# A change to a kernel

A Trainium2 kernel in Tile. Each change is traced through the code before it is run; then its result is given, and at the end why.

## The inputs

From the reference program:

~~~python
D_MODEL = 1024
BATCH = 1
SEQ = 512
DEPTH = 1
HEAD_DIM = 64
N_HEADS_A = 8
N_HEADS_B = 8
DIL_PATTERNS = ((128, 1), (512, 4), (2048, 16))
BAND_BLOCK = 128
ROT_DIM = HEAD_DIM // 4
ROPE_THETA = 500000.0
NSA_GROUPS = 2
NSA_HPG = N_HEADS_B // NSA_GROUPS
CMP_LEN = 32
CMP_STRIDE = 16
CMP_HIDDEN = 4 * HEAD_DIM
SLC_BLOCK = 64
SLC_TOPK = 16
WIN = 512
Q_CHUNK = 128
D_FF = 2816
CONV_W = 3
ALPHA = (2 * DEPTH) ** 0.25
BETA = (8 * DEPTH) ** -0.25
LN_EPS = 1e-5
NEG = -1e30
MIX_WIDTH = (N_HEADS_A + N_HEADS_B) * HEAD_DIM
IN_SPLITS = (N_HEADS_A * HEAD_DIM,) * 3 + (N_HEADS_B * HEAD_DIM,) + (NSA_GROUPS * HEAD_DIM,) * 6 + (N_HEADS_B * 3,)
IN_WIDTH = sum(IN_SPLITS)
kernel_name = 'hybrid_dilated_nsa_convffn'
_first_inputs = setup_inputs
_narrow_inputs = setup_inputs
~~~

The reference program's inputs, by name, type and shape:

~~~text
x: float32 [1, 512, 1024]
c: float32 [1, 1024]
w_ada: float32 [1, 1024, 6144]
b_ada: float32 [1, 6144]
w_in: float32 [1, 1024, 2840]
pe_cmp: float32 [1, 32, 64]
w_ck1: float32 [1, 2048, 256]
w_ck2: float32 [1, 256, 64]
w_cv1: float32 [1, 2048, 256]
w_cv2: float32 [1, 256, 64]
w_o: float32 [1, 1024, 1024]
ln1_g: float32 [1, 1024]
ln1_b: float32 [1, 1024]
w_up: float32 [1, 1024, 5632]
conv_w: float32 [1, 3, 2816]
conv_b: float32 [1, 2816]
w_down: float32 [1, 2816, 1024]
ln2_g: float32 [1, 1024]
ln2_b: float32 [1, 1024]
~~~

## The kernel

This version passes the check below. Parts that the changes do not touch are left out, as marked.

~~~python
import math
from contextlib import ExitStack
import numpy as np
import concourse.bass as bass
import concourse.tile as tile
from concourse import mybir
F32 = mybir.dt.float32
F32R = mybir.dt.float32r
PSUM = bass.MemoryType.PSUM
ALU = mybir.AluOpType
AF = mybir.ActivationFunctionType
S, D, HD, FF = 512, 1024, 64, 2816
NT = S // 128
KD = D // 128
KF = FF // 128
ALPHA = 2.0 ** 0.25
EPS = 1e-5
BIG = 1e30
def in_columns():
# ... lines 20 to 37 stand in the diff
    m['ccol'] = c_(f('c').reshape(KD, 128).T)
    w_ada = f('w_ada')[0].reshape(D, 6, D)
    m['ada_col'] = c_(np.stack([w_ada[:, s].T.reshape(KD, 128, D) for s in (1, 0)], 1))
    m['ada_row'] = c_(np.stack([k_tiles(w_ada[:, s]) for s in (2, 5, 4, 3)], 0))
    b_ada = f('b_ada')[0].reshape(6, KD, 128)
# ... lines 43 to 58 stand in the diff
    m['w_o'] = c_(np.stack([w_o[r] for r in rows_b + rows_a], 0))
    w_up = f('w_up')[0].reshape(KD, 128, 2, KF, 128)
    m['w_up'] = c_(w_up.transpose(3, 2, 1, 0, 4))
    cw = np.concatenate([f('conv_w')[0], f('conv_b')], 0)
    m['conv'] = c_(cw.reshape(4, KF, 128).transpose(2, 1, 0))
    m['w_down'] = c_(k_tiles(f('w_down')[0]))
    for n in ('ln1_g', 'ln1_b', 'ln2_g', 'ln2_b'):
        m[n] = c_(f(n))
    m.update(constants())
    return m
def constants():
    f4 = np.float32
    m = {'ident': np.eye(128, dtype=f4)}
    inv = (1.0 / (np.float32(500000.0) ** (np.arange(0, 16, 2, dtype=f4) / f4(16)))).astype(f4)
    ang = np.arange(S, dtype=f4)[:, None] * inv[None, :]
    cos, sin = np.cos(ang).astype(f4), np.sin(ang).astype(f4)
    cs = np.stack([np.concatenate([cos, cos], 1), np.concatenate([-sin, sin], 1)], 0)
    m['rope'] = np.ascontiguousarray(cs.reshape(2, NT, 128, 16).transpose(2, 0, 1, 3))
    dist = np.arange(128)[:, None] + 384 - np.arange(512)[None, :]
    mult = ((dist >= 0) & (dist <= 128)).astype(int) + ((dist >= 0) & (dist % 4 == 0)) + ((dist >= 0) & (dist % 16 == 0))
    mk = np.full((128, 2, 512), BIG, f4)
    mk[:, 0][mult > 0] = (-np.log(mult[mult > 0].astype(np.float64))).astype(f4)
    mk[:, 1][dist >= 0] = 0.0
    m['masks'] = mk
    t = np.arange(S).reshape(NT, 128).T
# ... lines 84 to 93 stand in the diff
    V, A, P, T = nc.vector, nc.scalar, nc.gpsimd, nc.tensor
    cst = ctx.enter_context(tc.tile_pool(name="cst", bufs=1))
    sb = ctx.enter_context(tc.tile_pool(name="sb", bufs=1))
    ps = ctx.enter_context(tc.tile_pool(name="ps", bufs=2, space=PSUM))
# ... lines 98 to 106 stand in the diff
        return slot('q4', 4, list(shape), dt, name)
    def row4(name):
        return slot('row', 2, [128, 1024], F32, name)
    def wraw(shape=(128, 1024)):
        return slot('wr', 3, list(shape), F32, 'wraw')
    def whl(shape=(128, 1024)):
        return slot('wh', 2, list(shape), F32R, 'whi'), slot('wl', 2, list(shape), F32R, 'wlo')
    def wk(name):
        return slot('wk', 4, [128, 512], F32, name)
    def pk(name):
        return slot('p', 3, [128, 512], F32, name)
    def bank(tag, name=None, shape=(128, 512)):
        return ps.tile(list(shape), F32, name=name or tag, tag=tag)
    def f(x):
        return x.bitcast(F32)
    def load(dst, src):
        nc.sync.dma_start(dst, src)
    def bcast(src_row, n):
        return bass.AP(tensor=src_row.tensor, offset=src_row.offset, ap=[[0, 128], [1, n]])
    def const(name, shape):
        t = cst.tile(list(shape), F32, name=name)
        load(t, a[name])
        return t
    def dump(name, t):
        if name in dbg:
            load(dbg[name], t)
    def split(raw, hi, lo, lo_engine=V):
        A.activation(hi, raw, AF.Copy)
        lo_engine.tensor_sub(lo, raw, f(hi))
    def mm3(o_, sh, sl, mh, ml, start, stop):
        T.matmul(o_, sh, mh, start=start, stop=False)
        T.matmul(o_, sh, ml, start=False, stop=False)
        T.matmul(o_, sl, mh, start=False, stop=stop)
    c1 = [pk('c1') for _ in range(2)]
    for h in range(2):
        load(c1[h][0:1, :], a['crow'][:, 512 * h:512 * h + 512])
    ccol = const('ccol', [128, KD])
    ident = const('ident', [128, 128])
    xt = []
    for t in range(NT):
        xt.append(q4('x'))
        load(xt[t], a['x'][128 * t:128 * t + 128, :])
    bcol = const('b_col', [128, 4, KD])
    nhalf = cst.tile([128, 1], F32, name='nhalf')
    V.memset(nhalf, -0.5)
    ones = cst.tile([128, 128], F32, name='ones')
    V.memset(ones, 1.0)
    crow = row4('crow')
    for h in range(2):
        pr = bank('tr', 'cb')
        T.matmul(pr, ones[0:1, :], c1[h][0:1, :], start=True, stop=True)
# ... lines 158 to 183 stand in the diff
            V.scalar_tensor_tensor(mod[:, s, j:j + 1], part[:, 0:1], part[:, 1:2], bcol[:, s, j:j + 1],
# ... lines 185 to 228 stand in the diff
        eng.tensor_mul(tmp[:, 1, :, :, 0:8], y[:, :, :, 8:16], st[:, :, :, 0:8].to_broadcast([128, 2, n, 8]))
        eng.tensor_mul(tmp[:, 1, :, :, 8:16], y[:, :, :, 0:8], st[:, :, :, 8:16].to_broadcast([128, 2, n, 8]))
        eng.tensor_add(y[:, :, :, 0:16], tmp[:, 0], tmp[:, 1])
    def product(w, ts, banks):
        wh, wl = w
        for t in range(NT):
            tk = slice(128 * t, 128 * t + 128)
            o_ = banks[t // 2][:, 256 * (t % 2):256 * (t % 2) + 256]
            for i, k in enumerate(ts):
                mm3(o_, uh[k][:, tk], ul[k][:, tk], wh[:, i, :], wl[:, i, :],
                    k == 0 and t % 2 == 0, k == KD - 1 and t % 2 == 1)
    def quad(i):
        banks = [bank('acc', 'quad') for _ in range(2)]
        for ts in (range(0, 4), range(4, 8)):
            w = wraw((128, 4, 256))
            load(w, a['w_quad'][i][:, ts[0]:ts[0] + 4, :])
            wh, wl = whl((128, 4, 256))
            split(w, wh, wl, P)
            product((wh, wl), ts, banks)
        return banks
    def evac_quad(banks, n, scale, eng):
        ys = []
        for b in range(2):
            src = banks[b].rearrange("p (t h d) -> p t h d", t=2, d=64)
            y = wk('yq').rearrange("p (t h d) -> p t h d", t=2, d=64)
            if n > 0:
                A.activation(y[:, :, 0:n], src[:, :, 0:n], AF.Copy, scale=-0.125)
            if n < 4:
                A.activation(y[:, :, n:4], src[:, :, n:4], AF.Copy)
            rotate(y, b, eng)
            ys.append(y)
        return ys
    def transposed(ys, p, tag='tr'):
        pt = bank(tag, 'qT')
        for t in range(NT):
            T.transpose(pt[:, 128 * t:128 * t + 128],
                        ys[t // 2][:, t % 2, 2 * p:2 * p + 2, :].rearrange("p h d -> p (h d)"), ident)
        return pt
    def q_stack(pt):
        e, o = t2('qe'), t2('qo')
        A.activation(e[0:64], pt[0:64], AF.Copy)
        A.activation(o[64:128], pt[64:128], AF.Copy)
        V.tensor_sub(e[64:128], pt[0:64], f(e[0:64]))
        V.tensor_sub(o[0:64], pt[64:128], f(o[64:128]))
        return e, o
    def k_stack(pt):
        res = []
        for b in (0, 64):
            c0 = 64 - b
            hh, ll = t2('khh'), t2('kll')
            A.activation(hh[b:b + 64], pt[b:b + 64], AF.Copy)
            A.activation(hh[c0:c0 + 64], pt[b:b + 64], AF.Copy)
            V.tensor_sub(ll[b:b + 64], pt[b:b + 64], f(hh[b:b + 64]))
            V.tensor_copy(ll[c0:c0 + 64], f(ll[b:b + 64]))
# ... lines 283 to 289 stand in the diff
        A.activation(d4[:, :, 0:4:3, :], s4, AF.Copy)
        V.tensor_sub(d4[:, :, 1, :], s4[:, :, 0, :], f(d4[:, :, 0, :]))
        V.tensor_sub(d4[:, :, 2, :], s4[:, :, 1, :], f(d4[:, :, 3, :]))
    def blocks_of(src, pe):
        res = []
        for q in range(4):
            raw = wk('braw')[:, 0:248].rearrange("p (l g n) -> p l g n", l=4, g=2)
            st = bs('bst', F32R, (128, 4, 124))
            for g in range(2):
                for par in range(2):
                    s_ = src[64 * g:64 * g + 64].rearrange("p (n l two) -> p two l n", l=8, two=2)
                    l0 = 4 * q
                    nb = l0 // 8
                    s_ = s_[:, par, l0 % 8:l0 % 8 + 4, nb:nb + 31]
                    pp = pe[64 * g:64 * g + 64].rearrange("p (l two) -> p two l", two=2)[:, par, l0:l0 + 4]
                    V.tensor_add(raw[64 * par:64 * par + 64, :, g, :], s_,
                                 pp.unsqueeze(2).to_broadcast([64, 4, 31]))
            raw2 = raw.rearrange("p l g n -> p l (g n)")
            V.tensor_copy(st[:, :, 0:62], raw2)
            V.tensor_sub(st[:, :, 62:124], raw2, f(st[:, :, 0:62]))
            res.append(st)
        return res
    def hidden(src, pe, w1):
        bl = blocks_of(src, pe)
        acc = bank('acc', 'hid')
        for q in range(4):
            w = wraw((128, 4, 256))
            load(w, a[w1][q])
            wh, wl = whl((128, 4, 256))
            split(w, wh, wl, P)
            for l in range(4):
                st = bl[q][:, l, :]
                T.matmul(acc[0:124, 0:256], st, wh[:, l, :], start=(q == 0 and l == 0), stop=False)
# ... lines 323 to 329 stand in the diff
        A.activation(x_, pt[:, 0:124], AF.Copy)
        z = wk('gz')[:, 0:124]
        V.tensor_mul(z, x_, x_)
        V.tensor_scalar(z, z, 0.044715, 1.0, op0=ALU.mult, op1=ALU.add)
        V.tensor_mul(z, z, x_)
        V.tensor_scalar_max(z, z, -50.0)
        A.activation(z, z, AF.Exp, scale=-2.0 * math.sqrt(2.0 / math.pi))
        V.tensor_scalar_add(z, z, 1.0)
# ... lines 338 to 428 stand in the diff
        V.tensor_tensor(p3, sp3, cmask[:, t, :].unsqueeze(1).to_broadcast([128, 8, 32]), op=ALU.add)
        V.tensor_reduce(m_[:, 0:8], p3, axis=mybir.AxisListType.X, op=ALU.min)
        V.tensor_tensor(p3, p3, m_[:, 0:8].unsqueeze(2).to_broadcast([128, 8, 32]), op=ALU.subtract)
        A.activation(p, p, AF.Exp, scale=-1.0)
        V.tensor_reduce(m_[:, 8:16], p3, axis=mybir.AxisListType.X, op=ALU.add)
        V.reciprocal(m_[:, 16:24], m_[:, 8:16])
        V.scalar_tensor_tensor(m_[:, 24:32], m_[:, 16:24], cvalid[:, t:t + 1], gates[:, t, 0:24:3],
                               op0=ALU.mult, op1=ALU.mult)
        P.tensor_mul(p3, p3, m_[:, 24:32].unsqueeze(2).to_broadcast([128, 8, 32]))
        pt = bank('tr', 'pcT')
# ... lines 439 to 449 stand in the diff
            ph = q4('pTh', F32R, (128, 4, 256))
            pl = q4('pTl', F32R, (128, 4, 256))
            for b in range(2):
                i = 2 * pr + b
                n = 128 * (i + 1)
                sp = bank('s', 'sp')
                qi = q[:, 128 * i:128 * i + 128]
                T.matmul(sp[:, 0:n], qi, hh[:, 0:n], start=True, stop=False)
                T.matmul(sp[:, 0:n], qi, ll[:, 0:n], start=False, stop=True)
                p = pk('p')
                m_ = cst.tile([128, 4], F32, name='sa_', tag='sa_', bufs=8)
                V.tensor_tensor_reduce(p[:, 0:n], sp[:, 0:n], masks[:, mask0 + 512 - n:mask0 + 512], 1.0, 3e38,
                                       op0=ALU.add, op1=ALU.min, accum_out=m_[:, 0:1])
                A.activation(p[:, 0:n], p[:, 0:n], AF.Exp, bias=m_[:, 0:1], scale=-1.0, accum_out=m_[:, 1:2])
                V.reciprocal(m_[:, 2:3], m_[:, 1:2])
                if gate is None:
                    P.tensor_scalar(p[:, 0:n], p[:, 0:n], m_[:, 2:3], 1.0, op0=ALU.mult, op1=ALU.mult)
                else:
                    P.tensor_scalar(p[:, 0:n], p[:, 0:n], m_[:, 2:3], gates[:, i, gate:gate + 1],
                                    op0=ALU.mult, op1=ALU.mult)
                pt = bank('tr', 'pT')
                for j in range(i + 1):
                    T.transpose(pt[:, 128 * j:128 * j + 128], p[:, 128 * j:128 * j + 128], ident)
                pt3 = pt[:, 0:n].rearrange("p (j q) -> p j q", q=128)
                dh = ph[:, 0:i + 1, 128 * b:128 * b + 128]
                A.activation(dh, pt3, AF.Copy)
                V.tensor_sub(pl[:, 0:i + 1, 128 * b:128 * b + 128], pt3, f(dh))
            top = 2 * pr + 1
            for j in range(top + 1):
                o0 = 128 if j == top else 0
                o_ = pv[:, 256 * pr + o0:256 * pr + 256]
# ... lines 481 to 532 stand in the diff
            load(w, a['ada_row'][s, k])
            if k == 0:
# ... lines 535 to 551 stand in the diff
        for h in range(2):
# ... lines 553 to 575 stand in the diff
    for k in range(KD):
        w = wraw()
        load(w, a['w_o'][k])
        P.tensor_mul(w, w, g1)
        tk_ = bs if k < 2 else t2
        hl = [[tk_('woh') for _ in range(2)], [tk_('wol') for _ in range(2)]]
        for h in range(2):
            split(w[:, 512 * h:512 * h + 512], hl[0][h], hl[1][h], V)
        wo.append(hl)
    def row_of(name):
        r = row4(name)
        load(r, bcast(a[name], D))
        return r
    g1r, b1r = row_of('ln1_g'), row_of('ln1_b')
    uh2 = [u2k('u2h') for _ in range(KD)]
    ul2 = [u2k('u2l') for _ in range(KD)]
    x1 = []
    def residual_norm(src, accs_, g_, b_):
        for h in range(2):
            hs = slice(512 * h, 512 * h + 512)
            V.scalar_tensor_tensor(src[:, hs], src[:, hs], ALPHA, accs_[h], op0=ALU.mult, op1=ALU.add)
        ag = stats(src)
        for i in range(len(g_)):
            w = D // len(g_)
            hs = slice(w * i, w * i + w)
            V.scalar_tensor_tensor(src[:, hs], src[:, hs], ag[:, 0:1], g_[i], op0=ALU.subtract, op1=ALU.mult)
            V.scalar_tensor_tensor(src[:, hs], src[:, hs], ag[:, 3:4], b_[i], op0=ALU.mult, op1=ALU.add)
    for t in range(NT):
        ac = [bank('acc' if t % 2 == 0 else 'pv', 'wo') for _ in range(2)]
        tk = slice(128 * t, 128 * t + 128)
# ... lines 606 to 612 left out
        ag = stats(xr)
# ... lines 614 to 617 left out
        for h in range(2):
            pt = bank('tr', 'x1T')
            y = wk('u2y')
            for j in range(4):
                T.transpose(pt[:, 128 * j:128 * j + 128], xh[h][:, 128 * j:128 * j + 128], ident)
            for j in range(4):
                jj = 4 * h + j
                c = slice(128 * j, 128 * j + 128)
                A.activation(y[:, c], pt[:, c], AF.Identity, bias=mod[:, 3, jj:jj + 1], scale=mod[:, 2, jj:jj + 1])
                A.activation(uh2[jj][:, tk], y[:, c], AF.Copy)
                V.tensor_sub(ul2[jj][:, tk], y[:, c], f(uh2[jj][:, tk]))
    dump('x1', x1[3])
    dump('u2', f(uh2[5]))
    conv = const('conv', [128, KF, 4])
    hh_, hl_ = [], []
    def up_weights(fi, gv):
        w = wraw((128, 8, 128))
        load(w, a['w_up'][fi, gv])
        wh, wl = whl((128, 8, 128))
        split(w, wh, wl, V)
        return wh, wl
    def up_mm(ps_, w, c0, c1):
        for k in range(KD):
            mm3(ps_[:, c0:c1], w[0][:, k, :], w[1][:, k, :], uh2[k][:, c0:c1], ul2[k][:, c0:c1],
                k == 0, k == KD - 1)
    def activate(fi, pg, pv):
        c = pk('cv')
        A.activation(c, pg, AF.Identity, bias=conv[:, fi, 3:4], scale=conv[:, fi, 2:3])
        V.scalar_tensor_tensor(c[:, 1:512], pg[:, 0:511], conv[:, fi, 1:2], c[:, 1:512], op0=ALU.mult, op1=ALU.add)
# ... lines 647 to 656 stand in the diff
        pg, pv = bank(tg, 'pg'), bank(tg, 'pvv')
        for ps_, gv in ((pg, 0), (pv, 1)):
            w = up_weights(fi, gv)
            if fi == 0:
                up_mm(ps_, w, 0, 384)
                up_mm(ps_, w, 384, 512)
# ... lines 663 to 674 stand in the diff
    g2r, b2r = halves('ln2_g'), halves('ln2_b')
    dacc = [[bank(tg, 'd') for _ in range(2)] for tg in ('acc', 's', 'pv', 'tr')]
    NL = 4
    def down_weights(k, hi, lo):
        w = wraw()
        load(w, a['w_down'][k])
        P.tensor_mul(w, w, g2)
        return w
    for k in range(KF - NL):
        w = down_weights(k, None, None)
        wh, wl = whl()
        split(w, wh, wl, V)
        for t in range(NT):
            tk = slice(128 * t, 128 * t + 128)
            for h in range(2):
                hs = slice(512 * h, 512 * h + 512)
                mm3(dacc[t][h], hh_[k][:, tk], hl_[k][:, tk], wh[:, hs], wl[:, hs], k == 0, False)
    tail = []
    for k in range(KF - NL, KF):
        w = down_weights(k, None, None)
        hl = [[u2k('dh') for _ in range(2)], [u2k('dl') for _ in range(2)]]
        for h in range(2):
            split(w[:, 512 * h:512 * h + 512], hl[0][h], hl[1][h], V)
        tail.append(hl)
    for t in range(NT):
        tk = slice(128 * t, 128 * t + 128)
# ... lines 701 to 717 left out
~~~

## The check

Each version is built for the chip and then run in the instruction-level simulator with its race detector on. The run must end, and the outputs must be finite and agree with the reference within bounds. A version can fail by a data race, a semaphore race, a deadlock, NaN or inf, wrong values, a read of memory that it has not written, or a refusal by the build. The simulator fills memory that was never written with NaN and refuses most reads of bytes that still belong to an earlier tile. Tile gives a tile its slot at its first write; tiles of one tag take their slots in the order in which the code first writes them, while other ready work may be reordered; a deadlock over slots is found when the kernel is built. The race detector takes semaphore waits and drains, with what follows from them, as order. Queue order serves between TensorE's matmuls and transposes, except in the row-tile case below; on another engine it does not order a compute instruction's write after an earlier compute instruction's read, whatever the distance. It also counts as data races, when nothing orders them, two engines on one PSUM bank and 32-partition quadrant, reads included; two matmuls from different row tiles of one tiling mode into one bank and quadrant; and two Pool instructions in which different Q7 cores both read or both write the same 16 partitions, the cores being counted from each operand's start partition. A wait on an engine's compute instruction covers its earlier compute instructions. Most reads of SBUF or PSUM bytes last written under another tensor's name are refused, padding included.

## Change 1, to the kernel above

~~~diff
--- before.py
+++ after.py
@@ -20,18 +20,19 @@
     qa, ka, va, qb, kc, vc, ksl, vsl, kw, vw, gl = (0, 512, 1024, 1536, 2048, 2176, 2304, 2432, 2560, 2688, 2816)
     def heads(base, *hs):
         return np.concatenate([base + 64 * h + np.arange(64) for h in hs])
-    first = np.concatenate([heads(ksl, 0, 1), heads(kw, 0, 1), heads(qb, 0, 4, 1, 5), heads(vsl, 0, 1), heads(vw, 0, 1)])
-    comp = np.concatenate([heads(kc, 0, 1), heads(vc, 0, 1), gl + np.arange(24)])
-    quads = [heads(qb, 2, 6, 3, 7), heads(va, 0, 1, 2, 3), heads(va, 4, 5, 6, 7)]
+    first = np.concatenate([heads(ksl, 0, 1), heads(kw, 0, 1), heads(qb, 0, 4, 1, 5),
+                            heads(kc, 0, 1), heads(vc, 0, 1), gl + np.arange(24)])
+    quads = [np.concatenate([heads(vsl, 0, 1), heads(vw, 0, 1)]), heads(qb, 2, 6, 3, 7),
+             heads(va, 0, 1, 2, 3), heads(va, 4, 5, 6, 7)]
     quads += [np.concatenate([heads(qa, 2 * j, 2 * j + 1), heads(ka, 2 * j, 2 * j + 1)]) for j in range(4)]
-    return first, comp, quads
+    return first, quads
 def k_tiles(w):
     return w.reshape(-1, 128, w.shape[-1])
 def layout(inp):
     f = lambda n: np.asarray(inp[n])
     c_ = np.ascontiguousarray
     w_in = f('w_in')[0]
-    first, comp, quads = in_columns()
+    first, quads = in_columns()
     m = {}
     m['x'] = c_(f('x')[0])
     m['crow'] = c_(f('c'))
@@ -43,16 +44,17 @@
     m['b_col'] = c_(np.stack([b_ada[s].T for s in (1, 0, 4, 3)], 1))
     m['b_row'] = c_(f('b_ada')[0].reshape(6, D)[[2, 5]])
     m['w_first'] = c_(k_tiles(w_in[:, first]))
-    m['w_comp'] = c_(k_tiles(w_in[:, comp]).transpose(1, 0, 2))
     m['w_quad'] = c_(np.stack([k_tiles(w_in[:, q]).transpose(1, 0, 2) for q in quads], 0))
     pe = f('pe_cmp')[0]
     for n, p_ in (('ck', 'k'), ('cv', 'v')):
         w1 = f('w_' + n + '1')[0].reshape(4, 4, 128, 256)
         m[p_ + '_w1'] = c_(w1.transpose(0, 2, 1, 3))
-    m['pe'] = c_(np.tile(pe.T, (2, 1)))
     w2k = f('w_ck2')[0]
-    m['w2'] = c_(np.concatenate([k_tiles(w).transpose(1, 0, 2).reshape(128, -1)
-                                 for w in (np.concatenate([w2k, w2k], 1), f('w_cv2')[0])], 1))
+    w2 = [k_tiles(w).transpose(1, 0, 2).reshape(128, -1) for w in (np.concatenate([w2k, w2k], 1), f('w_cv2')[0])]
+    fold = np.zeros((128, 62), np.float32)
+    fold[np.arange(62), np.arange(62)] = 1.0
+    fold[62 + np.arange(62), np.arange(62)] = 1.0
+    m['cmp_in'] = c_(np.concatenate(w2 + [np.tile(pe.T, (2, 1)), fold], 1))
     w_o = f('w_o')[0]
     rows_b = [512 + np.concatenate([64 * h + np.arange(64), 64 * (h + 4) + np.arange(64)]) for h in range(4)]
     rows_a = [128 * j + np.arange(128) for j in range(4)]
@@ -84,10 +86,6 @@
     n = np.arange(32)
     m['cmask'] = np.where((16 * n + 31 <= t[:, :, None]) & (n < 31), f4(0.0), f4(BIG)).astype(f4)
     m['cvalid'] = (t >= 31).astype(f4)
-    fold = np.zeros((124, 62), f4)
-    fold[np.arange(62), np.arange(62)] = 1.0
-    fold[62 + np.arange(62), np.arange(62)] = 1.0
-    m['fold'] = fold
     return m
 def body(ctx, tc, nc, a, out, dbg=None):
     dbg = dbg or {}
@@ -98,9 +96,11 @@
     def slot(tag, bufs, shape, dt=F32, name=None):
         return sb.tile(shape, dt, name=name or tag, tag=tag, bufs=bufs)
     def t2(name, dt=F32R, shape=(128, 512)):
-        return slot('t2', 42, list(shape), dt, name)
+        return slot('t2', 26, list(shape), dt, name)
     def bs(name, dt=F32R, shape=(128, 512)):
-        return slot('bs', 10, list(shape), dt, name)
+        return slot('bs', 8, list(shape), dt, name)
+    def to(name, dt=F32R):
+        return slot('o', 16, [128, 512], dt, name)
     def u2k(name, dt=F32R):
         return slot('u2', 16, [128, 512], dt, name)
     def q4(name, dt=F32, shape=(128, 1024)):
@@ -158,26 +158,29 @@
         A.activation(crow[:, 512 * h:512 * h + 512], pr, AF.Silu)
     A.activation(ccol, ccol, AF.Silu)
     def rstd_of(st):
-        ag = cst.tile([128, 4], F32, name='ag', tag='ag', bufs=6)
+        ag = cst.tile([128, 4], F32, name='ag', tag='ag', bufs=4)
         V.bn_aggr(ag[:, 0:2], st)
         V.tensor_scalar_add(ag[:, 2:3], ag[:, 1:2], EPS)
         P.tensor_tensor(ag[:, 3:4], ag[:, 2:3], nhalf, op=ALU.pow)
         return ag
     def stats(src):
-        st = cst.tile([128, 2, 6], F32, name='bn', tag='bn', bufs=6)
+        st = cst.tile([128, 2, 6], F32, name='bn', tag='bn', bufs=4)
         for h in range(2):
             V.bn_stats(st[:, h, :], src[:, 512 * h:512 * h + 512])
         return rstd_of(st)
+    def normalize(dst, src, ag):
+        nb = cst.tile([128, 1], F32, name='nb', tag='nb', bufs=4)
+        V.scalar_tensor_tensor(nb, ag[:, 0:1], -1.0, ag[:, 3:4], op0=ALU.mult, op1=ALU.mult)
+        A.activation(dst, src, AF.Identity, bias=nb, scale=ag[:, 3:4])
     for t in range(NT):
-        ag = stats(xt[t])
-        V.tensor_scalar(xt[t], xt[t], ag[:, 0:1], ag[:, 3:4], op0=ALU.subtract, op1=ALU.mult)
+        normalize(xt[t], xt[t], stats(xt[t]))
     mod = cst.tile([128, 4, KD], F32, name='mod')
     def ada_cols(j):
         for s in range(2):
             part = cst.tile([128, 2], F32, name='part', tag='part', bufs=4)
             for h in range(2):
                 hs = slice(512 * h, 512 * h + 512)
-                w = t2('ada', F32)
+                w = to('ada', F32)
                 load(w, a['ada_col'][j, s][:, hs])
                 V.tensor_tensor_reduce(w, w, crow[:, hs], 1.0, 0.0, op0=ALU.mult, op1=ALU.add,
                                        accum_out=part[:, h:h + 1])
@@ -185,44 +188,55 @@
                                    op0=ALU.add, op1=ALU.add)
         V.tensor_scalar_add(mod[:, 0, j:j + 1], mod[:, 0, j:j + 1], 1.0)
     uh, ul = [], []
-    accs = [[bank(tg, 'first') for _ in range(2)] for tg in ('acc', 's', 'pv')]
+    xT = []
     for j in range(KD):
-        ada_cols(j)
-        w = wraw((128, 768))
-        load(w, a['w_first'][j])
-        wh, wl = whl((128, 768))
-        split(w, wh, wl, P)
         pt = bank('tr', 'xT')
         for t in range(NT):
             T.transpose(pt[:, 128 * t:128 * t + 128], xt[t][:, 128 * j:128 * j + 128], ident)
-        y = t2('xTs', F32)
-        A.activation(y, pt, AF.Copy)
+        xT.append(t2('xTs', F32))
+        if j % 2 == 0:
+            A.activation(xT[j], pt, AF.Copy)
+        else:
+            V.tensor_copy(xT[j], pt)
+    accs = [[bank(tg, 'first') for _ in range(2)] for tg in ('acc', 's')]
+    cacc = [bank('pv', 'comp'), bank('pv', 'comp'), bank('tr', 'comp'), bank('tr', 'comp')]
+    NC1 = 512 + 280
+    for j in range(KD):
+        ada_cols(j)
+        w = wraw((128, NC1))
+        load(w, a['w_first'][j])
+        wh, wl = whl((128, NC1))
+        split(w, wh, wl, P)
+        y = xT[j]
         V.tensor_scalar(y, y, mod[:, 0, j:j + 1], mod[:, 1, j:j + 1], op0=ALU.mult, op1=ALU.add)
         h_, l_ = u2k('uh'), u2k('ul')
         split(y, h_, l_, V)
         uh.append(h_)
         ul.append(l_)
-        for i in range(3):
+        for i in range(2):
             cs = slice(256 * i, 256 * i + 256)
             for t in range(NT):
                 tk = slice(128 * t, 128 * t + 128)
                 o_ = accs[i][t // 2][:, 256 * (t % 2):256 * (t % 2) + 256]
                 mm3(o_, h_[:, tk], l_[:, tk], wh[:, cs], wl[:, cs], j == 0 and t % 2 == 0, j == KD - 1 and t % 2 == 1)
+        for t in range(NT):
+            tk = slice(128 * t, 128 * t + 128)
+            mm3(cacc[t][:, 0:280], h_[:, tk], l_[:, tk], wh[:, 512:], wl[:, 512:], j == 0, j == KD - 1)
     dump('u', f(uh[3]))
     rope = const('rope', [128, 2, NT, 16])
     masks = row4('masks')
     load(masks, a['masks'].rearrange("p a s -> p (a s)"))
     cmask = const('cmask', [128, NT, 32])
     cvalid = const('cvalid', [128, NT])
-    foldm = const('fold', [124, 62])
-    pe = const('pe', [128, 32])
-    w2t = t2('w2', F32)
-    load(w2t[:, 0:384], a['w2'])
-    kw2 = w2t[:, 0:256].rearrange("p (c m) -> p c m", c=2)
-    vw2 = w2t[:, 256:384].rearrange("p (c m) -> p c m", c=2)
+    cin = t2('cin', F32)
+    load(cin[:, 0:478], a['cmp_in'])
+    kw2 = cin[:, 0:256].rearrange("p (c m) -> p c m", c=2)
+    vw2 = cin[:, 256:384].rearrange("p (c m) -> p c m", c=2)
+    pe = cin[:, 384:416]
+    foldm = cin[0:124, 416:478]
     def rotate(y, b, eng):
         n = y.shape[2]
-        tmp = pk('rt')[:, 0:64 * n].rearrange("p (a t h d) -> p a t h d", a=2, t=2, d=16)
+        tmp = wk('rt')[:, 0:64 * n].rearrange("p (a t h d) -> p a t h d", a=2, t=2, d=16)
         ct = rope[:, 0, 2 * b:2 * b + 2, :].unsqueeze(2).to_broadcast([128, 2, n, 16])
         st = rope[:, 1, 2 * b:2 * b + 2, :].unsqueeze(2)
         eng.tensor_mul(tmp[:, 0], y[:, :, :, 0:16], ct)
@@ -283,7 +297,6 @@
             res.append((hh, ll))
         return res
     gates = cst.tile([128, NT, 24], F32, name='gates')
-    vb = []
     def v_split(dst, src, n):
         s4 = src.rearrange("p (n e d) -> p n e d", e=2, d=64)
         d4 = dst.rearrange("p (n s d) -> p n s d", s=4, d=64)
@@ -323,7 +336,7 @@
                 T.matmul(acc[0:124, 0:256], st, wl[:, l, :], start=False, stop=(q == 3 and l == 3))
         hs = wk('hs')
         A.activation(hs[0:124, 0:256], acc[0:124, 0:256], AF.Copy)
-        pt = bank('tr', 'hT')
+        pt = bank('acc', 'hT')
         for c_ in range(2):
             T.matmul(pt[:, 62 * c_:62 * c_ + 62], hs[0:124, 128 * c_:128 * c_ + 128], foldm, start=True, stop=True)
         x_ = wk('gx')[:, 0:124]
@@ -338,91 +351,79 @@
         V.reciprocal(z, z)
         return x_, z
     yk = evac_quad(accs[0], 0, 1.0, V)
-    kb = [k_stack(transposed(yk, p)) for p in range(2)]
     yq = evac_quad(accs[1], 4, -0.125, P)
-    qb = [q_stack(transposed(yq, p)) for p in range(2)]
-    vb = []
-    for b in range(2):
-        v_ = [t2('vb'), t2('vb')]
-        for t in range(2):
-            v_split(v_[t], accs[2][b][:, 256 * t:256 * t + 256], 2)
-        vb += v_
-    cacc = [bank('acc', 'comp'), bank('acc', 'comp'), bank('pv', 'comp'), bank('pv', 'comp')]
-    for k0 in (0, 3, 6):
-        n = min(k0 + 3, KD) - k0
-        w = wraw((128, 3, 280))
-        load(w[:, 0:n, :], a['w_comp'][:, k0:k0 + n, :])
-        wh, wl = whl((128, 3, 280))
-        split(w[:, 0:n, :], wh[:, 0:n, :], wl[:, 0:n, :], P)
-        for t in range(NT):
-            tk = slice(128 * t, 128 * t + 128)
-            for k in range(n):
-                kk = k0 + k
-                mm3(cacc[t][:, 0:280], uh[kk][:, tk], ul[kk][:, tk], wh[:, k, :], wl[:, k, :], kk == 0, kk == KD - 1)
     for t in range(NT):
         V.tensor_scalar_max(gates[:, t, :], cacc[t][:, 256:280], -80.0)
     A.activation(gates, gates, AF.Exp, scale=-1.0)
     V.tensor_scalar_add(gates, gates, 1.0)
     V.reciprocal(gates, gates)
     yc = []
-    for b in range(2):
-        y = wk('yc').rearrange("p (t h d) -> p t h d", t=2, d=64)
+    for b in (1, 0):
+        y = q4('yc', F32, (128, 2, 4, 64))
         for t in range(2):
             A.activation(y[:, t], cacc[2 * b + t][:, 0:256].rearrange("p (h d) -> p h d", d=64), AF.Copy)
         rotate(y[:, :, 0:2, :], b, P)
-        yc.append(y)
-    kc_r, vc_t = bs('kcr', F32), bs('vct', F32)
-    for p, dst in ((0, kc_r), (1, vc_t)):
-        A.activation(dst, transposed(yc, p), AF.Copy)
-    yq = evac_quad(quad(0), 4, -0.125, P)
-    qb += [q_stack(transposed(yq, p)) for p in range(2)]
-    kx, kz = hidden(kc_r, pe, 'k_w1')
-    V.tensor_mul(kz, kz, kx)
-    kcp = bank('tr', 'kcp')
-    for c_ in range(2):
-        T.matmul(kcp[:, 0:62], kw2[:, c_, :], kz[:, 62 * c_:62 * c_ + 62], start=c_ == 0, stop=c_ == 1)
+        yc.insert(0, y)
+    kb = [k_stack(transposed(yk, 0, 'tr'))]
+    qb = [q_stack(transposed(yq, 0, 's'))]
+    kb.append(k_stack(transposed(yk, 1, 'tr')))
+    qb.append(q_stack(transposed(yq, 1, 's')))
+    kc_r, vc_t = [bs('kcr', F32), bs('vct', F32)]
+    A.activation(kc_r, transposed(yc, 0, 'pv'), AF.Copy)
+    A.activation(vc_t, transposed(yc, 1, 'pv'), AF.Copy)
+    vb = []
+    def vb_product():
+        banks = quad(0)
+        for t in range(NT):
+            vb.append(t2('vb'))
+            v_split(vb[t], banks[t // 2][:, 256 * (t % 2):256 * (t % 2) + 256], 2)
     kch = cst.tile([128, 2, 32], F32R, name='kch')
     kcl = cst.tile([128, 2, 32], F32R, name='kcl')
-    V.memset(f(kch), 0.0)
-    V.memset(f(kcl), 0.0)
-    kc3 = kcp[:, 0:62].rearrange("p (g n) -> p g n", g=2)
-    A.activation(kch[:, :, 0:31], kc3, AF.Copy)
-    V.tensor_sub(kcl[:, :, 0:31], kc3, f(kch[:, :, 0:31]))
-    vx, vz = hidden(vc_t, pe, 'v_w1')
-    gd = wk('gd')
-    P.memset(gd, 0.0)
-    gd5 = gd.rearrange("p (c g r n) -> p c g r n", c=2, g=2, r=4)
-    vx4 = vx.rearrange("p (c g n) -> p c g n", c=2, g=2)
-    vz4 = vz.rearrange("p (c g n) -> p c g n", c=2, g=2)
-    for c_ in range(2):
-        for r in range(4):
-            V.tensor_mul(gd5[:, c_, :, r, 0:31], vx4[:, c_], vz4[:, c_])
-    vcp = bank('tr', 'vcp')
-    for g in range(2):
+    def comp_keys(src):
+        kx, kz = hidden(src, pe, 'k_w1')
+        V.tensor_mul(kz, kz, kx)
+        kcp = bank('acc', 'kcp')
         for c_ in range(2):
-            T.matmul(vcp[:, 64 * g:64 * g + 64], gd5[:, c_, g].rearrange("p r n -> p (r n)"), vw2[:, c_, :],
-                     start=c_ == 0, stop=c_ == 1)
-    vpad = [bs('vpad', F32R) for _ in range(2)]
-    for g in range(2):
-        V.memset(f(vpad[g]), 0.0)
-        hi, lo = (0, 64) if g == 0 else (64, 0)
-        for r in range(4):
-            rr = slice(32 * r, 32 * r + 32)
-            A.activation(vpad[g][rr, 128 * r + hi:128 * r + hi + 64], vcp[rr, 64 * g:64 * g + 64], AF.Copy)
-            V.tensor_sub(vpad[g][rr, 128 * r + lo:128 * r + lo + 64], vcp[rr, 64 * g:64 * g + 64],
-                         f(vpad[g][rr, 128 * r + hi:128 * r + hi + 64]))
-    def small(n=8):
-        return cst.tile([128, 32], F32, name='sm_', tag='sm_', bufs=2)
-    pch = [bs('pch') for _ in range(2)]
-    pcl = [bs('pcl') for _ in range(2)]
+            T.matmul(kcp[:, 0:62], kw2[:, c_, :], kz[:, 62 * c_:62 * c_ + 62], start=c_ == 0, stop=c_ == 1)
+        V.memset(f(kch), 0.0)
+        V.memset(f(kcl), 0.0)
+        kc3 = kcp[:, 0:62].rearrange("p (g n) -> p g n", g=2)
+        A.activation(kch[:, :, 0:31], kc3, AF.Copy)
+        V.tensor_sub(kcl[:, :, 0:31], kc3, f(kch[:, :, 0:31]))
+    def comp_values(src):
+        vx, vz = hidden(src, pe, 'v_w1')
+        gd = wk('gd')
+        P.memset(gd, 0.0)
+        gd5 = gd.rearrange("p (c g r n) -> p c g r n", c=2, g=2, r=4)
+        vx4 = vx.rearrange("p (c g n) -> p c g n", c=2, g=2)
+        vz4 = vz.rearrange("p (c g n) -> p c g n", c=2, g=2)
+        for c_ in range(2):
+            for r in range(4):
+                V.tensor_mul(gd5[:, c_, :, r, 0:31], vx4[:, c_], vz4[:, c_])
+        vcp = bank('acc', 'vcp')
+        for g in range(2):
+            for c_ in range(2):
+                T.matmul(vcp[:, 64 * g:64 * g + 64], gd5[:, c_, g].rearrange("p r n -> p (r n)"), vw2[:, c_, :],
+                         start=c_ == 0, stop=c_ == 1)
+        vp = cst.tile([128, 2, 128], F32R, name='vp')
+        for g in range(2):
+            hi, lo = (0, 64) if g == 0 else (64, 0)
+            src = vcp[:, 64 * g:64 * g + 64]
+            A.activation(vp[:, g, hi:hi + 64], src, AF.Copy)
+            V.tensor_sub(vp[:, g, lo:lo + 64], src, f(vp[:, g, hi:hi + 64]))
+        return vp
+    pc = {}
     def cmp_tile(t):
+        if t == 0:
+            pc['h'] = [bs('pch') for _ in range(2)]
+            pc['l'] = [bs('pcl') for _ in range(2)]
         sp = bank('s', 'sc')
         for h in range(8):
             g = h // 4
             q = qb[h % 4][g][:, 128 * t:128 * t + 128]
             T.matmul(sp[:, 32 * h:32 * h + 32], q, kch[:, g, :], start=True, stop=False)
             T.matmul(sp[:, 32 * h:32 * h + 32], q, kcl[:, g, :], start=False, stop=True)
-        m_ = small()
+        m_ = cst.tile([128, 32], F32, name='sm_', tag='sm_', bufs=2)
         p = pk('pc')[:, 0:256]
         p3 = p.rearrange("p (h n) -> p h n", h=8)
         sp3 = sp[:, 0:256].rearrange("p (h n) -> p h n", h=8)
@@ -439,11 +440,9 @@
         for g in range(2):
             T.transpose(pt[:, 128 * g:128 * g + 128], p[:, 128 * g:128 * g + 128], ident)
         for g in range(2):
-            A.activation(pch[g][:, 128 * t:128 * t + 128], pt[:, 128 * g:128 * g + 128], AF.Copy)
-            V.tensor_sub(pcl[g][:, 128 * t:128 * t + 128], pt[:, 128 * g:128 * g + 128],
-                         f(pch[g][:, 128 * t:128 * t + 128]))
-    for t in range(NT):
-        cmp_tile(t)
+            c = slice(128 * t, 128 * t + 128)
+            A.activation(pc['h'][g][:, c], pt[:, 128 * g:128 * g + 128], AF.Copy)
+            V.tensor_sub(pc['l'][g][:, c], pt[:, 128 * g:128 * g + 128], f(pc['h'][g][:, c]))
     def attend(pv, q, kk, vsel, mask0, gate, first, last):
         hh, ll = kk
         for pr in range(2):
@@ -481,52 +480,61 @@
                 T.matmul(o_, vsel(j), ph[:, j, o0:256], start=(first and pr == 0 and j == 0), stop=False)
                 T.matmul(o_, vsel(j), pl[:, j, o0:256], start=False, stop=(last and pr == 1 and j == top))
     oh, ol = [None] * 8, [None] * 8
-    def fold_side(y, pv, e):
-        tmp = wk('ft')
+    ypair = [None] * 8
+    def fold_side(idx, pv, e):
+        if e == 0:
+            ypair[idx] = slot('y', 2, [128, 512], F32, 'y')
+        y = ypair[idx]
+        tmp = pk('ft')
         mn, ot = (0, 64) if e == 0 else (64, 0)
         A.activation(tmp[mn:mn + 64], pv[ot:ot + 64], AF.Copy)
         V.tensor_add(y[mn:mn + 64], pv[mn:mn + 64], tmp[mn:mn + 64])
-    def finish_pair(idx, y):
-        oh[idx], ol[idx] = t2('oh'), t2('ol')
-        V.tensor_copy(oh[idx], y)
-        P.tensor_sub(ol[idx], y, f(oh[idx]))
-    def nsa_pair(h):
-        y = t2('y', F32)
-        for e in range(2):
+        if e == 1:
+            oh[idx], ol[idx] = to('oh'), to('ol')
+            V.tensor_copy(oh[idx], y)
+            P.tensor_sub(ol[idx], y, f(oh[idx]))
+    def nsa(h, e, typ, pv=None):
+        if typ == 0:
             pv = bank('pv', 'pvb')
-            hd = h + 4 * e
-            for typ in range(2):
-                def vsel(j, typ=typ, e=e):
-                    c0 = 256 * typ + 128 * e
-                    return vb[j][:, c0:c0 + 128]
-                attend(pv, qb[h][e], kb[typ][e], vsel, 512, 3 * hd + 1 + typ, typ == 0, False)
-            vp = vpad[e][:, 128 * h:128 * h + 128]
-            T.matmul(pv, vp, pch[e], start=False, stop=False)
-            T.matmul(pv, vp, pcl[e], start=False, stop=True)
-            fold_side(y, pv, e)
-        finish_pair(h, y)
+        def vsel(j):
+            c0 = 256 * typ + 128 * e
+            return vb[j][:, c0:c0 + 128]
+        attend(pv, qb[h][e], kb[typ][e], vsel, 512, 3 * (h + 4 * e) + 1 + typ, typ == 0, False)
+        return pv
+    def nsa_end(h, e, pv):
+        r = slice(32 * h, 32 * h + 32)
+        T.matmul(pv, vpad[r, e, :], pc['h'][e][r], start=False, stop=False)
+        T.matmul(pv, vpad[r, e, :], pc['l'][e][r], start=False, stop=True)
+        fold_side(h, pv, e)
+    def nsa_head(h, e):
+        pv = nsa(h, e, 0)
+        late()
+        nsa(h, e, 1, pv)
+        late()
+        nsa_end(h, e, pv)
     va_t = [[None] * 2 for _ in range(NT)]
     def va_product(half):
-        banks = quad(1 + half)
+        banks = quad(2 + half)
         for t in range(NT):
             va_t[t][half] = t2('va')
             v_split(va_t[t][half], banks[t // 2][:, 256 * (t % 2):256 * (t % 2) + 256], 2)
     qa, ka = {}, {}
+    held = {}
     def a_product(j):
-        ys = evac_quad(quad(3 + j), 2, -0.125, P)
-        qa[j] = q_stack(transposed(ys, 0))
-        ka[j] = k_stack(transposed(ys, 1))
-    def a_pair(j):
-        y = t2('y', F32)
-        for e in range(2):
-            pv = bank('pv', 'pva')
-            def vsel(jj, e=e):
-                c0 = 256 * (j % 2) + 128 * e
-                return va_t[jj][j // 2][:, c0:c0 + 128]
-            attend(pv, qa[j][e], ka[j][e], vsel, 0, None, True, True)
-            fold_side(y, pv, e)
-        finish_pair(4 + j, y)
-    def ada_sum(s):
+        held[j] = evac_quad(quad(4 + j), 2, -0.125, P)
+    def a_stacks(j):
+        ys = held.pop(j)
+        qa[j] = q_stack(transposed(ys, 0, 'acc'))
+        ka[j] = k_stack(transposed(ys, 1, 'acc'))
+    def a_head(j, e):
+        pv = bank('pv', 'pva')
+        def vsel(jj):
+            c0 = 256 * (j % 2) + 128 * e
+            return va_t[jj][j // 2][:, c0:c0 + 128]
+        attend(pv, qa[j][e], ka[j][e], vsel, 0, None, True, True)
+        late()
+        fold_side(4 + j, pv, e)
+    def ada_sum(s, res):
         acc = row4('arow')
         for k in range(KD):
             w = wraw()
@@ -535,17 +543,25 @@
                 V.tensor_scalar(acc, w, ccol[:, 0:1], None, op0=ALU.mult)
             else:
                 V.scalar_tensor_tensor(acc, w, ccol[:, k:k + 1], acc, op0=ALU.mult, op1=ALU.add)
-        return acc
+            if k < KD - 1:
+                yield
+        res.append(acc)
     def ada_late_cols():
         for i, s in ((2, 2), (3, 3)):
-            acc = ada_sum(s)
+            res = []
+            yield from ada_sum(s, res)
+            acc = res[0]
             pr = bank('s', 'gc')
             for j in range(KD):
                 T.matmul(pr[:, j:j + 1], acc[:, 128 * j:128 * j + 128], ones[:, 0:1], start=True, stop=True)
             V.tensor_add(mod[:, i, :], pr[:, 0:KD], bcol[:, i, :])
-        V.tensor_scalar_add(mod[:, 2, :], mod[:, 2, :], 1.0)
-    def ada_row(s):
-        acc = ada_sum(s)
+            if i == 2:
+                V.tensor_scalar_add(mod[:, 2, :], mod[:, 2, :], 1.0)
+            yield
+    def ada_row(s, out_):
+        res = []
+        yield from ada_sum(s, res)
+        acc = res[0]
         b1 = slot('wr', 3, [128, 1024], F32, 'b1')
         load(b1[0:1, :], a['b_row'][s:s + 1, :])
         V.tensor_add(acc[0:1, :], acc[0:1, :], b1[0:1, :])
@@ -553,23 +569,60 @@
             pr = bank('s', 'gr')
             T.matmul(pr, ones, acc[:, 512 * h:512 * h + 512], start=True, stop=True)
             A.activation(acc[:, 512 * h:512 * h + 512], pr, AF.Copy)
-        return acc
-    nsa_pair(0)
+        out_.append(acc)
+        yield
+    g1l, g2l = [], []
+    def late_steps():
+        yield from ada_late_cols()
+        yield from ada_row(0, g1l)
+    steps = late_steps()
+    def late():
+        next(steps, None)
+    vb_product()
+    held['q'] = evac_quad(quad(1), 4, -0.125, P)
+    pv0 = nsa(0, 0, 0)
+    late()
+    comp_keys(kc_r)
+    nsa(0, 0, 1, pv0)
+    late()
+    ys = held.pop('q')
+    qb += [q_stack(transposed(ys, p, 'acc')) for p in range(2)]
+    vpad = comp_values(vc_t)
+    pv1 = nsa(0, 1, 0)
+    late()
     va_product(0)
+    nsa(0, 1, 1, pv1)
+    late()
+    for t in range(NT):
+        cmp_tile(t)
     a_product(0)
-    nsa_pair(1)
-    a_pair(0)
+    nsa_end(0, 0, pv0)
+    nsa_end(0, 1, pv1)
+    nsa_head(1, 0)
     a_product(1)
-    nsa_pair(2)
-    a_pair(1)
+    a_stacks(0)
+    nsa_head(1, 1)
+    a_head(0, 0)
     va_product(1)
+    a_stacks(1)
+    a_head(0, 1)
+    nsa_head(2, 0)
     a_product(2)
-    nsa_pair(3)
-    a_pair(2)
+    nsa_head(2, 1)
+    a_head(1, 0)
     a_product(3)
-    ada_late_cols()
-    g1 = ada_row(0)
-    a_pair(3)
+    a_stacks(2)
+    a_head(1, 1)
+    nsa_head(3, 0)
+    a_stacks(3)
+    nsa_head(3, 1)
+    a_head(2, 0)
+    a_head(2, 1)
+    for _ in steps:
+        pass
+    a_head(3, 0)
+    a_head(3, 1)
+    g1 = g1l[0]
     dump('oh', f(oh[0]))
     dump('oa', f(oh[7]))
     wo = []
@@ -647,10 +700,13 @@
         V.scalar_tensor_tensor(c[:, 2:512], pg[:, 0:510], conv[:, fi, 0:1], c[:, 2:512], op0=ALU.mult, op1=ALU.add)
         A.activation(c, c, AF.Gelu_apprx_tanh)
         V.tensor_mul(c, c, pv)
-        h_, l_ = (bs('hh'), bs('hl')) if fi < 5 else (t2('hh'), t2('hl'))
+        mk = bs if fi < 4 else (t2 if fi < 17 else to)
+        h_, l_ = mk('hh'), mk('hl')
         split(c, h_, l_, P)
         hh_.append(h_)
         hl_.append(l_)
+    def late2(st):
+        next(st, None)
     tags = ['s', 'acc', 'pv']
     for fi in range(KF):
         tg = tags[fi % 3]
@@ -663,12 +719,16 @@
             else:
                 up_mm(ps_, w, 0, 512)
         activate(fi, pg, pv)
+        if fi == 8:
+            steps = ada_row(1, g2l)
+        if fi > 8:
+            late2(steps)
     dump('h', f(hh_[7]))
-    g2 = ada_row(1)
+    g2 = g2l[0]
     def halves(name):
         res = []
         for h in range(2):
-            r = t2(name, F32)
+            r = to(name, F32)
             load(r, bass.AP(tensor=a[name].tensor, offset=a[name].offset + 512 * h, ap=[[0, 128], [1, 512]]))
             res.append(r)
         return res
~~~

### Trace

1. Hunks in order.
- Layout: `first` becomes 792 columns, `comp` is dropped, and `quads` gains index 0 (vsl, vw). `cmp_in` packs w2, pe and fold.
- Tags: t2 42→26, bs 10→8, new `o` (16) and `y` (2), and `ag`/`bn` 6→4.
- `normalize` is new, with tile `nb`. `ada` tiles move to `o`.
- All xT transposes come first. `cacc` sits in pv and tr, and the comp product joins the first loop.
- `cin` replaces three loads, and `rt` moves from p to wk.
- `hT`, `kcp` and `vcp` move to acc. `yc` moves to q4.
- `vpad` becomes `vp` [128,2,128], used by K=32 row slices.
- Heads are split, `held` keeps wk tiles, and ada sums become generators.
- `hh`/`hl` are spread over bs, t2 and o. The ln2 rows move to `o`.

2. Column indices. `first` is 256 (ksl, kw) + 256 (qb 0,4,1,5) + 256 (kc, vc) + 24 = 792 = `NC1`. `wh[:, 512:]` has 280 columns, matching `cacc[t][:, 0:280]`, and gates read 256:280. Quads: 0 is v, 1 is q heads 2,6,3,7, 2 and 3 are va, and 4+j is A. The calls `quad(0)`, `quad(1)`, `quad(2 + half)` and `quad(4 + j)` agree. `cmp_in` is 384+32+62 = 478, and `load(cin[:, 0:478]...)` writes everything the views read. Indices close.

3. First-loop PSUM. acc 2, s 2, pv 2 and tr 2 make 8 banks. The xT tiles pass through tr before `cacc[2:4]` are written, and nothing in the j loop asks for another bank. Each cacc bank has one group, start at j=0 and stop at j=7. The accs banks keep one start per bank at t even.

4. wk has 4 slots. After `evac_quad(accs[0])`, yk0 and yk1 live. yq0 and its rt take the other two, then yq1 replaces that rt. Where does the second yq `rt` go? It waits for yk, whose last readers are the transposes into tr. Those need cacc[2] and cacc[3] released. Their readers are the gates max and the activations into `q4('yc')`, with b=1 first, and neither needs wk. The transposes of yk pair 1 stand after those of yq pair 0 in the code, but use another PSUM tag, so as ready work they may run first. They need no t2 slot. Both yk tiles are then freed and rt is placed. No cycle.

5. The same pattern returns in `a_product(1)` before `a_stacks(0)`. held[0] has 2 slots, then y0, rt, y1 of held[1]. The last rt waits for held[0]. The quad's acc banks are evacuated by activations into y0 and y1, so both acc transposes of held[0] can run and free it. `a_product(3)` before `a_stacks(2)` is identical. During `hidden`, held['q'] takes 2, leaving 2 for braw, then hs/x_, then x_/z. In comp_values, held['q'] has already been transposed, so gd fits.

6. t2 with 26 slots. kb 8, qb 8, vb 4 and va half 0 4 make 24; cin is gone after comp_values.
- After head (0,*) and (1,0): 21. `a_stacks(0)` wants 6, so the sixth waits for nsa_head(1,1), which uses no t2 or acc tile. Then 26.
- a_head(0,0) frees qa[0][0] and two ka tiles: 23. va half 1 wants 4, and the fourth waits for a_head(0,1), which reads only half 0. Then 24.
- `a_stacks(1)`: qe and qo make 26. khh and kll of b=0 follow nsa_head(2,0) and (2,1), each freeing one q tile. The count is 22+4 = 26. `a_head(1,0)` reads exactly qa[1][0] and ka[1][0], which exist, and frees 3 for the second pair.

7. Is there a hidden cycle in that last stall? The k bank stays in acc, so `a_product(2)` waits. Its two wraw tiles can still be split into the two wh/wl slots, which frees wr for `late()`. a_head(1,0) uses s, tr, pv, p, q4 and y, none of them behind acc. It closes.
- `a_stacks(2)`: 22 base, 3 of pair 1 and qe make 26. a_head(1,1) frees 3 plus four va half 0 tiles. The rest fits.

8. pv tag: pv0 and pv1 hold both slots from nsa(0,1,0) until `nsa_end(0,0,pv0)`. Between them the products use acc, `cmp_tile` uses s and tr, and `late` uses s. No third pv tile is asked for.

9. bs, 8 slots: kcr, vct and 4 bst, then 4 more as the key ones go, then pch/pcl 4. `woh` k<2 takes 8, and fi<4 takes 8. t2 takes 24 for wo, then fi 4..16 gives 13×2 = 26. `o` takes fi 17..21 = 10, plus 4 ln2 halves = 14. Row: crow, masks, then arow after crow; g1 and masks are gone before the ln1 rows complete.

10. K=32 products. cmp_tile's transpose puts head r of group g in rows 32r..32r+31. `vcp` is replicated over r through gd, so `vp[32h.., e]` is the right value block. The hi and lo writes cover all 128 columns, so no byte is unwritten. Row 31 of each block is zero from `P.memset(gd, 0.0)`. Operands both start at 32h, a legal row position. Is this a row-tile race in pv? The two products at the end share one row tile, and the earlier matmuls of the same head into pv use all 128 rows, another mode. The check names different row tiles of one mode, so queue order serves between these. Start is False, and earlier matmuls have written all 512 columns, so the bits are set.

11. Generators. ada_sum yields 7 times; `for _ in steps` drains before `g1l[0]`. For g2, fi 9..21 give 13 nexts against 8 needed. `mod[:, 2]` gets its +1 once. `b1` waits for one wr slot, which is freed by the sums.

12. Space per partition: t2 53248, bs 16384, o 32768, u2 32768, q4 16384, row 8192, wr 12288, wh+wl 16384, wk 8192, p 6144, y 4096 = 206848. The printed cst tiles, padded to 32 bytes, come to 5824: ident 512, ones 512, rope 512, cmask 512, vp 1024, kch+kcl 512, gates 384, conv 352, sm_ 256, sa_ 256, bn 256, b_col, mod, ag, nb and part 128 each, ccol, nhalf and cvalid 32 each. Sum 212672, against about 208 KiB, the usable size the Trainium skill gives in its SBUF page. It fits by a narrow margin. Lines 606 to 617 and 701 to 717 are left out, and any tag there is unseen.

13. normalize: nb = -mean·rstd, then Identity(x·rstd + nb) equals the old formula. It is in place on ScalarE, with [128,1] operands in SBUF. Legal.

14. Weighing: slot orders close with little slack, and space is the narrowest margin. The riskiest new access is the K=32 matmul into pv; it closes on `r = slice(32 * h, 32 * h + 32)` being used for both operands and both products. The forecast is a pass, with residual doubt on deadlock and space.

Verdict before the run: it passes the check (chance of passing: 77 in 100).

### Result

The version passed the check.

## Why change 1 passed

A near version deadlocked:

~~~text
DeadlockException: Deadlock detected!
Tile gd_1467 (needed by I-1468, InstMemset from kernel.py::396) is waiting for a slot of tag 'wk' of pool 'sb' (bufs=4); all of that tag's slots are held by gx_1457, gz_1459, yq_1081, yq_1088.
Tile sc_1862 (needed by I-1863, InstMatmult from kernel.py::424) is waiting for a slot of tag 's' of pool 'ps' (bufs=2); all of that tag's slots are held by sc_1794, sc_1828.
Tile whi_1934 (needed by I-1936, InstActivation from kernel.py::134) is waiting for a slot of tag 'wh' of pool 'sb' (bufs=2); all of that tag's slots are held by whi_1591, whi_1645.
[cut]
~~~

From that version to this one:

~~~diff
--- before.py
+++ after.py
@@ -586,7 +586,7 @@
     nsa(0, 0, 1, pv0)
     late()
-    vpad = comp_values(vc_t)
     ys = held.pop('q')
     qb += [q_stack(transposed(ys, p, 'acc')) for p in range(2)]
+    vpad = comp_values(vc_t)
     pv1 = nsa(0, 1, 0)
     late()
~~~

The place most easily broken is the `wk` tag with its four slots. `held['q'] = evac_quad(quad(1), 4, -0.125, P)` parks two `yq` tiles there until their transposes. Inside `comp_values`, `hidden` returns `vx` and `vz` in two more `wk` tiles, and `gd = wk('gd')` needs a slot while both are still unread.

In this version `ys = held.pop('q')` and the `q_stack(transposed(ys, p, 'acc'))` calls stand before `vpad = comp_values(vc_t)`. The transposes therefore come ahead of every `acc` bank of `comp_values`, both `yq` slots can be freed, and `gd` gets one.

The near version has the call first. Its message says `gd_1467` waits for `wk`, held by `gx_1457`, `gz_1459`, `yq_1081` and `yq_1088`. `gx` and `gz` are freed only by the multiplications that write `gd`. The `yq` tiles are freed only by transposes into `acc`, and that tag's first writes follow code order: `vcp = bank('acc', 'vcp')` would come first, and its matmuls read `gd`. That closes the cycle. The rule on first-write order is the check's; the holders are the message's; the `acc` link is read from the code. The waits of `sc_1862` and `whi_1934` are likely consequences.

On a chip. No chip run of this version is shown, and a pass in the simulator leaves that open.

The trace in hindsight. The forecast was right. Step 5 decided it: "In comp_values, held['q'] has already been transposed, so gd fits". It gave the fact in one sentence and did not work out the `acc` order that makes the reverse order fatal. Step 14 named the K=32 matmul as the riskiest access; the near run shows a narrower point at `gd`.

The recount agrees: `t2` peaks at 26, `g2` gets 13 calls for 8 needed, and the listed space is 206848 + 5824 = 212672 bytes, a narrow margin below about 208 KiB.

The pass settles the doubts on slot order, space and the row-sliced product for this check. Step 12 left the tags in the omitted lines open; the build accepted them.

To carry over. When tiles are held in a small tag across a later helper, count the helper's peak in that tag, and check that the operations freeing the held tiles do not queue, in another tag's first-write order, behind a tile that needs the blocked slot.
